# A change to a kernel

A Trainium2 kernel in raw Bass. Each change is traced through the code before it is run; then its result is given, and at the end why.

## The inputs

From the reference program:

~~~python
D_MODEL = 1024
BATCH = 1
SEQ = 512
DEPTH = 1
HEAD_DIM = 64
NORM_EPS = 1e-6
RWKV_HEADS = 8
RWKV_WIDTH = RWKV_HEADS * HEAD_DIM
LORA_DECAY = 64
LORA_AAA = 64
LORA_GATE = 128
RWKV_COLS = 3 * RWKV_WIDTH + LORA_DECAY + LORA_AAA + LORA_GATE
RWKV_SPLITS = (RWKV_WIDTH, 2 * RWKV_WIDTH, 3 * RWKV_WIDTH,
               3 * RWKV_WIDTH + LORA_DECAY, 3 * RWKV_WIDTH + LORA_DECAY + LORA_AAA)
RWKV_GN_EPS = 64e-5
CONV_WIDTH = 512
CONV_K = 3
CONV_COLS = 3 * CONV_WIDTH
ATTN_GROUPS = ((128, 1), (512, 4), (2048, 16))
HEADS_PER_GROUP = 4
ATTN_HEADS = HEADS_PER_GROUP * len(ATTN_GROUPS)
ATTN_WIDTH = ATTN_HEADS * HEAD_DIM
ATTN_COLS = 3 * ATTN_WIDTH
ATTN_OUT_WIDTH = HEADS_PER_GROUP * HEAD_DIM
ALIBI_MAX_EXP = 8.0
N_BRANCH = 3
GATE_COLS = N_BRANCH * D_MODEL
IN_COLS = RWKV_COLS + CONV_COLS + ATTN_COLS + GATE_COLS
IN_SPLITS = (RWKV_COLS, RWKV_COLS + CONV_COLS, RWKV_COLS + CONV_COLS + ATTN_COLS)
D_FF = ((8 * D_MODEL + 767) // 768) * 256
~~~

The reference program's inputs, by name, type and shape:

~~~text
x: float32 [1, 512, 1024]
norm_mix_pre: float32 [1, 1024]
norm_mix_post: float32 [1, 1024]
norm_ffn_pre: float32 [1, 1024]
norm_ffn_post: float32 [1, 1024]
w_in: float32 [1, 1024, 8704]
rwkv_mu: float32 [1, 1792]
rwkv_w0: float32 [1, 512]
rwkv_w_up: float32 [1, 64, 512]
rwkv_a0: float32 [1, 512]
rwkv_a_up: float32 [1, 64, 512]
rwkv_g_up: float32 [1, 128, 512]
rwkv_k_k: float32 [1, 512]
rwkv_k_a: float32 [1, 512]
rwkv_r_k: float32 [1, 8, 64]
rwkv_ln_w: float32 [1, 512]
rwkv_ln_b: float32 [1, 512]
conv_w: float32 [1, 3, 512]
w_branch: float32 [1, 1280, 1024]
w_out: float32 [1, 1024, 1024]
w_ffn_in: float32 [1, 1024, 5632]
w_ffn_out: float32 [1, 2816, 1024]
~~~

## The kernel

This version passes the check below. Parts that the changes do not touch are left out, as marked.

~~~python
import math
from contextlib import ExitStack
import concourse.bass as bass
from concourse import mybir
def hybrid_layer(nc, x, norm_mix_post, norm_ffn_pre, norm_ffn_post, w_in, rwkv_w_up, rwkv_a_up, rwkv_g_up,
                 rwkv_ln_w, rwkv_ln_b, w_branch, w_out, w_ffn_in, w_ffn_out, x_t, channel_params, out, spill):
    F = mybir.dt.float32
    R = mybir.dt.float32r
    I32 = mybir.dt.int32
    ALU = mybir.AluOpType
    ACT = mybir.ActivationFunctionType
    AX = mybir.AxisListType.X
    P = 128
    SEQ, D = x.shape[1], x.shape[2]
    NT = SEQ // P
    KT = D // P
    HD = 64
    RW = rwkv_ln_w.shape[1]
    NH = RW // HD
    NJ = RW // P
    CW = 512
    CJ = CW // P
    HG, NG, NK = 4, 3, 2
# ... lines 24 to 27 left out
    FT = w_ffn_out.shape[1] // P
    DFF = FT * P
    RT = 3 * NJ + 2
    GATE0 = w_in.shape[2] - 3 * D
    PROJ_T = GATE0 // P
    CONV_T = 0
# ... lines 34 to 36 left out
    NORM_EPS, GN_EPS = 1e-6, 64e-5
# ... lines 38 to 40 left out
    PITCH = SEQ + PAD
    LEVELS = 6
    SC = 256
    SLOT = KT * SC
# ... lines 45 to 47 left out
    LO_PARTS = 4
    S_REST = N_RWKV + NT * PER_T
    N_LEFT = N_WIN - S_REST
    N_MERGE, N_OUT, N_FIN, N_FOUT = D // SC, KT // 2, FT, FT // 2
# ... lines 52 to 55 left out
    S_FOUT = S_FIN + N_FIN
    N_SLOTS = S_FOUT + N_FOUT
    C_MU = 0
    C_W0 = C_MU + RT
    C_A0 = C_W0 + NJ
    C_KK = C_A0 + NJ
    C_KA = C_KK + NJ
    C_RK = C_KA + NJ
    C_CONV = C_RK + NJ
    C_PRE = C_CONV + 3 * CJ
# ... lines 66 to 74 stand in the diff
            return (4 * math.prod(shape[1:]) + 31) // 32 * 32
        def fixed(name, shape, dt=F):
            t = nc.alloc_sbuf_tensor_at(name, shape, dt, offset=top[0])
            top[0] += size(shape)
            return t
        w_raw = fixed("w_raw", [P, 2, SLOT])
        w_hi = fixed("w_hi", [P, 2, SLOT], R)
        w_lo = fixed("w_lo", [P, 2, SLOT], R)
# ... lines 83 to 88 left out
        head_rows = nc.alloc_sbuf_tensor_at("head_rows", [P, 2 * P], F, offset=top[0])
# ... lines 90 to 96 left out
        stat = fixed("stat", [P, 64])
# ... lines 98 to 100 left out
        def arena(name, shape, offset, dt=F):
# ... lines 102 to 108 left out
        AT_Q = up32(ATT_T * PITCH * 4)
        y_c, AT_TAIL = arena("y_c", [P, 2, SEQ], AT_YC)
        causal, _ = arena("causal", [P, 2, P], AT_Q)
        wide_mask, _ = arena("wide_mask", [P, LEVELS, HD], AT_Q + 4 * 2 * P)
# ... lines 113 to 119 left out
        all_ones, o = arena("all_ones", [P, P], o)
        assert o <= AT_YC
        PITCH4 = 4 * PITCH
        bias_win, _ = arena("bias_win", [P, HG, 2 * P], AT_YC)
# ... lines 124 to 132 left out
        skip_f, _ = arena("skip_f", [P, P], AT_ROWS + 4 * 2 * NJ * P)
        weights, _ = arena("weights", [P, NK, SEQ], AT_TAIL)
# ... lines 135 to 140 left out
        yb_lo, _ = arena("yb_lo", [P, CJ, PITCH], CONV_T * PITCH4, R)
# ... lines 142 to 155 left out
        wt, _ = arena("wt", [P, NH, HD], o)
        cum, o = arena("cum", [P, NJ, P], e)
        tt, _ = arena("tt", [P, NH, HD], e)
# ... lines 159 to 161 left out
        qb, _ = arena("qb", [P, NH, HD // 2], o)
        sq, o = arena("sq", [P, NJ, P], e)
        xs, _ = arena("xs", [P, NH, HD], e)
# ... lines 165 to 175 left out
        y_a, _ = arena("y_a", [P, NJ, SEQ], (o + 512 + 511) // 512 * 512)
# ... lines 177 to 185 left out
        x_in, o = arena("x_in", [P, NT, D], AT_C)
        gain_mix, o = arena("gain_mix", [P, D], o)
        x_gained, o = arena("x_gained", [P, NT, D], o)
        gain_pre, o = arena("gain_pre", [P, D], o)
        gain_both, o = arena("gain_both", [P, D], o)
        f_hi, o = arena("f_hi", [P, FT, SEQ], 0, R)
        f_lo, o = arena("f_lo", [P, FT, SEQ], o, R)
        x1, o = arena("x1", [P, NT, D], o)
        gain_ffn, o = arena("gain_ffn", [P, D], o)
        f_sig, e = arena("f_sig", [P, SEQ], o)
        f_act, e = arena("f_act", [P, SEQ], e)
        squares, _ = arena("squares", [P, D], o)
        row, _ = arena("row", [P, D], e)
        f_gate, e = arena("f_gate", [P, SEQ], e)
        f_up, e = arena("f_up", [P, SEQ], e)
        x1_wide, o = arena("x1_wide", [P, NT, D], 0)
        z_gained, o = arena("z_gained", [P, 2, D], o)
        ps = ctx.enter_context(nc.psum_tensor("ps", [P, 8, SEQ], F))
        class Signal:
            def __init__(self, name, per=1):
                self.sem, self.per = ctx.enter_context(nc.semaphore(name)), per
            def at(self, turn=0, k=0):
                return turn * self.per + k + 1
        def sem(name):
# ... lines 210 to 215 stand in the diff
        b_hi_ready, b_lo_ready, ones_ready = sem("b_hi_ready"), sem("b_lo_ready"), sem("ones_ready")
        sq_made, sq_added, sum_done = sem("sq_made"), sem("sq_added"), sem("sum_done")
        root_x_ready, rstd_x_ready, a_ready = sem("root_x_ready"), sem("rstd_x_ready"), sem("a_ready")
        ln_loaded, spilled = sem("ln_loaded"), [sem("spilled_even"), sem("spilled_odd")]
        win_loaded, dil_loaded, conv_loaded = sem("win_loaded"), sem("dil_loaded"), sem("conv_loaded")
        conv_step, scores_read = sem("conv_step"), sem("scores_read")
# ... lines 222 to 225 left out
        xin_loaded, gains_loaded, out_stored = sem("xin_loaded"), sem("gains_loaded"), sem("out_stored")
        gain_ffn_loaded = sem("gain_ffn_loaded")
        dve_chain, act_chain, pool_chain = sem("dve_chain"), sem("act_chain"), sem("pool_chain")
        ident_ready = sem("ident_ready")
        consts_ready = sem("consts_ready")
        eps_ready = sem("eps_ready")
        z_squared, x1_squared = sem("z_squared"), sem("x1_squared")
# ... lines 233 to 258 left out
        y_std, y_ready, y_turned, y_a_ready = Signal("y_std"), Signal("y_ready"), Signal("y_turned"), Signal("y_a_ready")
        state_zero = sem("state_zero")
        y_hi_ready, y_lo_ready = sem("y_hi_ready"), sem("y_lo_ready")
        att_tile_done = sem("att_tile_done")
        att_merged, pair_merged, merged_ready = sem("att_merged"), sem("pair_merged"), sem("merged_ready")
        z_tile_done, z_root, x1_ready = sem("z_tile_done"), sem("z_root"), sem("x1_ready")
# ... lines 265 to 270 stand in the diff
            return proj[:, j0:j0 + n, lo:lo + width]
        def head_of(gi, hh, which):
            rows, j = slice(HD * (hh % 2), HD * (hh % 2) + HD), hh // 2
            return proj[rows, ATT_T + which * AJ + 2 * gi + j, PAD:PAD + SEQ]
        def sort_tokens(ap):
            return ap.rearrange("p (i r) -> p r i", r=STRIDE)
# ... lines 277 to 280 left out
        def lo_of(n, q=LO_PARTS - 1):
            return n * LO_PARTS + (q + 1)
# ... lines 283 to 287 left out
        own = [slice(HD * c, HD * c + HD) for c in range(2)]
# ... lines 289 to 299 left out
        def in_scores(kind, n, k, g):
            c = P * (n + k + 1) if kind == 0 else P * (2 * n + g - 1)
            return slice(c, c + P)
# ... lines 303 to 313 left out
        top_of = lambda kind, t=slice(0, NT): small[:, 0:NK * NT * HG].rearrange("p (g t h) -> p g t h", g=NK, t=NT)[:, kind, t]
        sum_of = lambda kind, t=slice(0, NT): stat[:, 0:NK * NT * HG].rearrange("p (g t h) -> p g t h", g=NK, t=NT)[:, kind, t]
# ... lines 316 to 319 left out
        z_of = lambda t: ps[:, 2 * t:2 * t + 2].rearrange("p a b -> p (a b)")
# ... lines 321 to 327 left out
            def link(self, ins):
                self.k += 1
                ins.then_inc(self.sem, 1)
                self.eng.wait_ge(self.sem, self.turn * self.per + self.base + self.k)
# ... lines 332 to 339 left out
        def _(sp):
# ... lines 341 to 345 left out
            def load(n, parts):
                b = par(n)
                if not (isinstance(n, int) and n < 2):
                    sp.wait_ge(lo_ready, lo_of(n - 2))
                for dst, src in parts:
                    sp.dma_start(dst, src).then_inc(raw_loaded[b], 16)
# ... lines 352 to 355 left out
            sp.dma_start(params[:, 0:N_PARAMS], channel_params).then_inc(params_loaded, 16)
            xt = x_t.rearrange("(k p) t -> p k t", p=P)
            for i, (k0, k1) in enumerate(PIECES):
                sp.dma_start(x_ct[:, k0:k1], xt[:, k0:k1]).then_inc(piece_loaded[i], 16)
                sp.dma_start(half8(0)[:, k0:k1], wi[0][:, k0:k1]).then_inc(piece_loaded[i], 16)
            par.b = 1
            load(1, [(half8(1), wi[1])])
            sp.dma_start(lora_up[0:HD, :], rwkv_w_up[0]).then_inc(ups_loaded, 16)
            sp.dma_start(lora_up[HD:P, :], rwkv_a_up[0]).then_inc(ups_loaded, 16)
            sp.dma_start(g_up[:], rwkv_g_up[0]).then_inc(ups_loaded, 16)
            sp.dma_start(ln_wb[:, 0], rwkv_ln_w.broadcast_to((P, RW))).then_inc(ln_loaded, 16)
            sp.dma_start(ln_wb[:, 1], rwkv_ln_b.broadcast_to((P, RW))).then_inc(ln_loaded, 16)
            wi2 = w_in[0].rearrange("(k p) (n two c) -> n two p k c", p=P, c=SC, two=2)
            FIRST_LATE = S_REST - 3
            with sp.Fori(1, FIRST_LATE // 2, 1) as i:
# ... lines 371 to 374 left out
            sp.wait_ge(xm_ready.sem, NT)
            for b in range(2):
                sp.wait_ge(spilled[b], 16 * (3 * CJ // 4))
            sp.dma_start(cols(CONV_T, 3 * CJ), sd[:, SPILL_CONV:SPILL_CONV + 3 * CJ]).then_inc(conv_loaded, 16)
# ... lines 379 to 381 left out
            sp.wait_ge(y_ready.sem, NT)
            for b in range(2):
                sp.wait_ge(spilled[b], 16 * ((3 * CJ + 3 * AJ + 3) // 4))
            for which in range(3):
                sp.dma_start(cols(ATT_T + which * AJ, 2), sd[:, SPILL_ATT + which * AJ:SPILL_ATT + which * AJ + 2]).then_inc(win_loaded, 16)
# ... lines 387 to 389 left out
            for which in range(3):
                sp.dma_start(cols(ATT_T + which * AJ + 2, AJ - 2),
# ... lines 392 to 395 left out
            def load_gates(g):
                for br in range(2):
                    sp.dma_start(g_ab[:, g % 2, br], gate[br][:, 2 * g:2 * g + 2]).then_inc(g_ab_loaded[g % 2], 16)
# ... lines 399 to 403 left out
            sp.wait_ge(pv_done, N_PAIRS)
            sp.wait_ge(spilled[1 - last], SPILLED[1 - last])
            sp.wait_ge(spilled[last], SPILLED[last] - 16)
            sp.dma_start(g_att[:, 0:KT // 2], gate[2][:, 0:KT // 2]).then_inc(g_att_loaded[0], 16)
            sp.wait_ge(spilled[last], SPILLED[last])
            sp.dma_start(g_att[:, KT // 2:KT], gate[2][:, KT // 2:KT]).then_inc(g_att_loaded[1], 16)
            load_merge(1)
            sp.wait_ge(y_lo_ready, BT)
            load_gates(0)
            load_gates(1)
            for g in range(2, N_MERGE):
                load_merge(g)
                sp.wait_ge(pair_merged, g - 1)
# ... lines 417 to 420 left out
            sp.wait_ge(slot_used, S_OUT)
            sp.wait_ge(pair_merged, N_MERGE)
            sp.dma_start(x_in[:], x[0].rearrange("(t p) d -> p t d", p=P)).then_inc(xin_loaded, 16)
            sp.dma_start(gain_mix[:], norm_mix_post.broadcast_to((P, D))).then_inc(gains_loaded, 16)
            sp.dma_start(gain_pre[:], norm_ffn_pre.broadcast_to((P, D))).then_inc(gains_loaded, 16)
            sp.dma_start(gain_ffn[:], norm_ffn_post.broadcast_to((P, D))).then_inc(gain_ffn_loaded, 16)
            wf2 = w_ffn_in[0].rearrange("(k p) (half n two c) -> n two half p k c", p=P, c=P, half=2, two=2)
            with sp.Fori(0, N_FIN // 2, 1) as i:
                for b in range(2):
                    par.b = (S_FIN + b) % 2
                    dst = w_raw[:, par.b].rearrange("p (k half c) -> p k half c", k=KT, half=2)
                    load(i * 2 + (S_FIN + b), [(dst[:, :, 0], wf2[i, b, 0]), (dst[:, :, 1], wf2[i, b, 1])])
# ... lines 433 to 439 stand in the diff
            if i is None:
                return value
            return i * (stride // 2 * (32 if n >= S_FIN else 16)) + value
        @block.gpsimd
        def _(pool):
            g = nc.gpsimd
            ch = Chain(pool, pool_chain)
            link = ch.link
            def low(n, b):
                pool.wait_ge(hi_ready, n + 1)
                for q in range(LO_PARTS):
                    c = slice(q * SLOT // LO_PARTS, (q + 1) * SLOT // LO_PARTS)
                    g.tensor_tensor(w_lo[:, b, c], w_raw[:, b, c], w_hi[:, b, c].bitcast(F), ALU.subtract).then_inc(lo_ready, 1)
            for i, (k0, k1) in enumerate(PIECES):
                c = slice(k0 * SC, k1 * SC)
                if k1 < KT:
                    pool.wait_ge(piece_hi_ready, i + 1)
                else:
                    pool.wait_ge(hi_ready, 1)
                g.tensor_tensor(w_lo[:, 0, c], w_raw[:, 0, c], w_hi[:, 0, c].bitcast(F),
                                ALU.subtract).then_inc(piece_lo_ready if k1 < KT else lo_ready, 1 if k1 < KT else LO_PARTS)
# ... lines 461 to 468 left out
            for half in range(2):
                rows = slice(HD * half, HD * half + HD)
# ... lines 471 to 476 left out
            pool.wait_ge(lo_ready, lo_of(1))
# ... lines 478 to 491 left out
            for half in range(2):
                r = slice(HD * half, HD * half + HD)
# ... lines 494 to 512 left out
            with pool.Fori(S_REST // 2 + 1, N_SLOTS // 2, 1) as i:
# ... lines 514 to 516 left out
        def _(act):
# ... lines 518 to 520 left out
            def high(n, loaded, b):
                act.wait_ge(raw_loaded[b], loaded)
                if not (isinstance(n, int) and n < 2):
                    act.wait_ge(slot_used, n - 1)
                s.copy(w_hi[:, b], w_raw[:, b]).then_inc(hi_ready, 1)
            def root_mean_square(src, junk, c, root, squared, n, done):
                s.activation(junk, src, ACT.Square, accum_out=stat[:, c:c + 1]).then_inc(squared, 1)
                act.wait_ge(squared, n)
                s.activation(stat[:, root:root + 1], stat[:, c:c + 1], ACT.Sqrt, bias=stat[:, S_EPS:S_EPS + 1],
                             scale=1.0 / D).then_inc(done, 1)
            def z_root_of(t, turn, slots):
                if t < NT - 1:
                    act.wait_ge(z_tile_done, turn * (NT - 1) + t + 1)
                else:
                    act.wait_ge(slot_used, slots)
                root_mean_square(z_of(t), squares[:], S_Z + t, (S_SIGMA, S_Z)[turn] + t, z_squared, turn * NT + t + 1, z_root)
            def x1_root_of(t):
                act.wait_ge(x1_ready, t + 1)
                root_mean_square(x1[:, t], squares[:], S_X + t, S_X + t, x1_squared, t + 1, x1_root)
            def high_turned(t):
# ... lines 541 to 546 stand in the diff
                c = slice(k0 * SC, k1 * SC)
                s.copy(w_hi[:, 0, c], w_raw[:, 0, c]).then_inc(piece_hi_ready if k1 < KT else hi_ready, 1)
# ... lines 549 to 555 stand in the diff
                s.activation(sq_x[:, k % 2] if k else sq_sum[:], x_ct[:, k], ACT.Square).then_inc(sq_made, 1)
            high(2, raw_value(2), 0)
            act.wait_ge(eps_ready, 1)
            act.wait_ge(sum_done, 1)
            s.activation(rstd_x[:], ps[:, 6], ACT.Sqrt, bias=stat[:, S_EPS:S_EPS + 1], scale=1.0 / D).then_inc(root_x_ready, 1)
            high(3, raw_value(3), 1)
            for i in range(NT):
                if i == 2:
                    high(4, raw_value(4), 0)
                act.wait_ge(a_ready, i + 1)
                s.copy(a_hi[:, 2 * i:2 * i + 2], x_ct[:, 2 * i:2 * i + 2]).then_inc(a_hi_ready, 1)
            for n in range(5, N_RWKV + 2):
                high(n, raw_value(n), n % 2)
            beside = spill[0:2 * NT * PER_T].rearrange("(i k two) p s -> i k p two s", k=PER_T, two=2)
            def rwkv(T):
                def need(sig_, k=0):
                    act.wait_ge(sig_.sem, sig_.at(T, k))
                def next_high(turn, k):
                    n = N_RWKV + k + 2
                    high(turn * PER_T + n, raw_value(n, turn, PER_T), n % 2)
                def evacuate(q):
# ... lines 577 to 582 left out
                    else:
                        act.wait_ge(slot_used, T * PER_T + (N_RWKV + k + 1))
                    tile = T * 2 * PER_T + q - 3 * CJ
                    if 0 <= tile < 3 * AJ and tile % AJ >= 2:
                        s.copy(spill_buf[:, b, half].rearrange("p (r i) -> p r i", r=STRIDE),
                               sort_tokens(ps[:, 6 + half])).then_inc(spill_copied, 1)
                    else:
                        s.copy(spill_buf[:, b, half], ps[:, 6 + half]).then_inc(spill_copied, 1)
# ... lines 591 to 602 left out
                s.activation(sq[:], kk[:], ACT.Square).then_inc(sq_ready.sem, 1)
# ... lines 604 to 606 left out
                s.copy(g_tok[:], ps[:, 2].rearrange("p (h c) -> p h c", h=NH)).then_inc(g_ready.sem, 1)
                need(ssq_ready)
                s.activation(sq[:], sq[:], ACT.Sqrt).then_inc(norm_ready.sem, 1)
# ... lines 610 to 613 left out
                s.activation(ep[:], cum[:], ACT.Exp, scale=-DECAY)
                s.activation(prev[:], prev[:], ACT.Exp, scale=-DECAY)
                s.activation(cum[:], cum[:], ACT.Exp, scale=DECAY).then_inc(exps_ready.sem, 1)
# ... lines 617 to 619 left out
                for c in range(2):
                    s.copy(bk_tok[:, c], ps[:, 4 + c].rearrange("p (h c) -> p h c", h=NJ))
                for c in range(2):
                    last = s.copy(uv[own[c], c], ps[own[c], 0].rearrange("p (h c) -> p h c", h=NH))
# ... lines 624 to 627 left out
                s.copy(by_bank(wt[:]), ps[:, 3:5, 0:2 * P].rearrange("p a (h t) -> p a h t", t=HD)).then_inc(w_ready.sem, 1)
                for c in range(2):
                    r = other[c]
                    need(x_done, c)
                    s.copy(xs[r], ps[r, 4 + c].rearrange("p (h v) -> p h v", h=NH)).then_inc(x_ready.sem, 1)
                    need(u_done, c)
                    s.copy(uv[r, c], ps[r, 1].rearrange("p (h v) -> p h v", h=NH)).then_inc(u_ready.sem, 1)
# ... lines 635 to 638 left out
                s.activation(y2[:], y1[:], ACT.Square).then_inc(y_sq.sem, 1)
                need(y_var)
                s.activation(small[:, 48:48 + NH], small[:, 48:48 + NH], ACT.Sqrt).then_inc(y_std.sem, 1)
# ... lines 642 to 647 left out
                dst = y_a[:].rearrange("p j (t c) -> p j t c", c=P)
                s.copy(dst[:, :, T], ps[:, 5].rearrange("p (j c) -> p j c", j=NJ)).then_inc(y_a_ready.sem, 1)
# ... lines 650 to 656 left out
            def keep(i):
# ... lines 658 to 662 left out
                else:
                    act.wait_ge(slot_used, n + 1)
                s.copy(spill_buf[:, b, half], ps[:, LEFT_BANK[i]]).then_inc(spill_copied, 1)
# ... lines 666 to 671 left out
            def exponents(u):
                kind, hh = u // HG, u % HG
                act.wait_ge(scores_max, u + 1)
                for t in range(NT):
                    c = slice(2 * P * t + (P if kind == 0 and t == 0 else 0), 2 * P * (t + 1))
                    last = s.activation(p_buf[:, u % 4, c], p_buf[:, u % 4, c], ACT.Exp, bias=less_top(u)[:, t:t + 1],
                                        accum_out=sum_of(kind, t)[:, hh:hh + 1])
                last.then_inc(probs_ready, 1)
            def turned_copy(u):
# ... lines 681 to 684 left out
                s.copy(pt_buf[:, u % 2, 0:n], ps[:, 4:6].rearrange("p a b -> p (a b)")[:, 0:n]).then_inc(probs_t_ready, 1)
            act.wait_ge(conv_step, 5)
            act.wait_ge(y_a_ready.sem, NT)
            for t in range(2 * NJ):
                s.copy(y_hi(t), y_part(t)).then_inc(y_hi_ready, 1)
# ... lines 690 to 716 left out
            def gate_att(part):
                act.wait_ge(g_att_loaded[part], 16)
                c = slice(part * half, part * half + half)
# ... lines 720 to 726 left out
            for t in range(2 * NJ, BT):
                act.wait_ge(y_c_ready, t - 2 * NJ + 1)
                s.copy(y_hi(t), y_part(t)).then_inc(y_hi_ready, 1)
            gate_att(1)
            high(S_MERGE[1], raw_value(S_MERGE[1]), S_MERGE[1] % 2)
            gates(0)
            high(S_MERGE[2], raw_value(S_MERGE[2]), S_MERGE[2] % 2)
            gates(1)
            for g in range(N_MERGE):
                if g > 0:
                    n = S_MERGE[g] + 2
                    high(n, raw_value(n), n % 2)
                act.wait_ge(pair_merged, g + 1)
                s.copy(a_hi[:, 2 * g:2 * g + 2], merged[:, 2 * g:2 * g + 2]).then_inc(merged_ready, 1)
                if g + 2 < N_MERGE:
                    gates(g + 2)
            for m in range(N_OUT - 2):
                high(S_OUT + m + 2, raw_value(S_OUT + m + 2), (S_OUT + m) % 2)
            z_root_of(0, 0, S_FIN)
            z_root_of(1, 0, S_FIN)
            high_turned(0)
            high(S_FIN, raw_value(S_FIN), S_FIN % 2)
            high_turned(1)
            z_root_of(2, 0, S_FIN)
            z_root_of(3, 0, S_FIN)
            high_turned(2)
            high(S_FIN + 1, raw_value(S_FIN + 1), (S_FIN + 1) % 2)
# ... lines 754 to 756 left out
            def ffn_in(i):
                for b in range(2):
# ... lines 759 to 761 left out
                    high(n + S_FIN + 2, raw_value(S_FIN + 2 + b, i) if not isinstance(i, int) else raw_value(S_FIN + 2 + b + 2 * i),
                         (S_FIN + b) % 2)
                    act.wait_ge(f_act_ready, n + 1)
                    dst = f_hi[:].rearrange("p (n two) t -> p n two t", two=2)
                    s.copy(dst[:, i, b], f_act[:]).then_inc(f_hi_ready, 1)
            with act.Fori(0, N_FIN // 2 - 1, 1) as i:
                ffn_in(i)
# ... lines 769 to 791 stand in the diff
            link(v.tensor_scalar(params[:, C_OMKA:C_OMKA + NJ], params[:, C_KA:C_KA + NJ], -1.0, 1.0, ALU.mult, ALU.add))
            pre = [params[:, C_PRE + k:C_PRE + k + 1] for k in range(KT)]
            for k in range(KT):
# ... lines 795 to 803 stand in the diff
                if k >= 2:
                    dve.wait_ge(sq_added, k - 1)
                v.tensor_tensor(sq_sum[:], sq_sum[:], sq_x[:, k % 2], ALU.add).then_inc(sq_added, 1)
            dve.wait_ge(root_x_ready, 1)
            v.reciprocal(rstd_x[:], rstd_x[:]).then_inc(rstd_x_ready, 1)
            dve.wait_ge(rstd_x_ready, 1)
            def unscaled_out(n):
                dve.wait_ge(slot_used, n + 1)
# ... lines 812 to 814 left out
            def low_part(i):
                dve.wait_ge(a_hi_ready, i + 1)
                k = slice(2 * i, 2 * i + 2)
                v.tensor_tensor(a_lo[:, k], x_ct[:, k], a_hi[:, k].bitcast(F), ALU.subtract).then_inc(a_lo_ready, 1)
            MIXED_AFTER = {N_UNSCALED: (0, 6), N_UNSCALED + 1: (6, RT - 2), N_RWKV - 1: (RT - 2, RT)}
            def mix_tokens(T, j0, j1):
                js = slice(j0, j1)
                now = proj[:, js, PAD:PITCH].rearrange("p j (t c) -> p j t c", c=P)[:, :, T]
                before = proj[:, js, PAD - 1:PITCH - 1].rearrange("p j (t c) -> p j t c", c=P)[:, :, T]
                link(v.tensor_tensor(xm[:, js], before, now, ALU.subtract))
                link(v.tensor_tensor(xm[:, js], xm[:, js], over(params[:, C_MU + j0:C_MU + j1], (P, j1 - j0, P)), ALU.mult))
                return v.tensor_tensor(xm[:, js], xm[:, js], now, ALU.add)
            slope = [2.0 ** (-8.0 * (a + 1) / (HG * NG)) for a in range(HG * NG)]
            def window_bias():
# ... lines 829 to 833 left out
                for hh in range(HG):
                    last = v.scalar_tensor_tensor(out=bias_win[:, hh], in0=dist_f[:], scalar=-slope[hh],
                                                  in1=mask_f[:], op0=ALU.mult, op1=ALU.add)
                link(last)
            def dilated_bias():
# ... lines 839 to 845 left out
                for gi in range(1, NG):
                    mask = ahead_f if DILATION[gi] == STRIDE else skip_f
                    for hh in range(HG):
                        last = v.scalar_tensor_tensor(out=bias_dil[:, hh, (gi - 1) * P:gi * P], in0=step_f[:],
                                                      scalar=-STRIDE * slope[gi * HG + hh], in1=mask[:],
                                                      op0=ALU.mult, op1=ALU.add)
# ... lines 852 to 864 left out
            for n in range(N_UNSCALED, N_RWKV):
                dve.wait_ge(slot_used, n + 1)
# ... lines 867 to 903 left out
            def rwkv(T):
# ... lines 905 to 914 left out
                v.tensor_tensor(sig[:, 1], ps[:, 1].rearrange("p (j t) -> p j t", j=NJ), par(C_A0), ALU.add).then_inc(z_ready.sem, 1)
# ... lines 916 to 921 left out
                v.tensor_tensor(prev[:], cum[:], sig[:, 0], ALU.subtract).then_inc(sums_run.sem, 1)
# ... lines 923 to 958 left out
                for lv in range(LEVELS):
# ... lines 960 to 968 left out
                    dst = first_half[lv](tt[:])
                    if lv == 0:
                        need(q_ready, 0)
                        hn = "p h n b -> p (h n) b"
                        add = qb[:].rearrange("p h (n b) -> p h n b", b=1).rearrange(hn)
                        dst = dst.rearrange(hn)
                    else:
                        need(t_done, lv - 1)
                        add = ps[:, 1:4:2, 0:P].rearrange("p a (m b) -> p a m b", b=1 << lv)
                        dst = dst.rearrange("p (a h) n b -> p a (h n) b", a=2)
                    v.tensor_tensor(dst, dst, add, ALU.add).then_inc(t_ready.sem, 1)
# ... lines 980 to 1005 left out
                v.tensor_scalar(small[:, 48:48 + NH], small[:, 48:48 + NH], 1.0 / HD, GN_EPS, ALU.mult, ALU.add).then_inc(y_var.sem, 1)
# ... lines 1007 to 1059 left out
            def low_parts(t0, t1):
                for t in range(t0, t1):
                    dve.wait_ge(y_hi_ready, t + 1)
                    v.tensor_tensor(y_lo(t), y_part(t), y_hi(t).bitcast(F), ALU.subtract).then_inc(y_lo_ready, 1)
# ... lines 1064 to 1082 left out
            v.tensor_tensor(token_blocks(weights[row4, 1]), unsort(ps[row4, 1]), token_blocks(top4),
                            ALU.subtract).then_inc(mix_max, 1)
# ... lines 1085 to 1092 left out
            for j in range(2):
# ... lines 1094 to 1097 left out
                v.tensor_tensor(y_c[:, j], y_c[:, j], term, ALU.add).then_inc(y_c_ready, 1)
            dve.wait_ge(y_c_ready, 2)
            low_parts(2 * NJ, BT)
            for k in range(KT):
# ... lines 1102 to 1104 left out
                else:
                    dve.wait_ge(slot_used, S_ATT + 1)
                v.tensor_tensor(merged[:, k], ps[:, k % 4], g_att[:, k], ALU.mult).then_inc(att_merged, 1)
            dve.wait_ge(att_merged, KT)
            for g in range(N_MERGE):
                dve.wait_ge(slot_used, S_MERGE[g] + 1)
# ... lines 1111 to 1120 left out
                v.tensor_tensor(a_lo[:, 2 * g:2 * g + 2], pair, a_hi[:, 2 * g:2 * g + 2].bitcast(F), ALU.subtract).then_inc(a_lo_ready, 1)
# ... lines 1122 to 1128 left out
            sigma = lambda t: stat[:, S_SIGMA + t:S_SIGMA + t + 1]
            z_rstd = lambda t: stat[:, S_Z + t:S_Z + t + 1]
            x_root = lambda t: stat[:, S_X + t:S_X + t + 1]
            def z_with_gains(t):
                dve.wait_ge(z_squared, t + 1)
                link(v.tensor_tensor(z_gained[:, t % 2], z_of(t), gain_both[:], ALU.mult))
            def widened(t):
                dve.wait_ge(z_root, t + 1)
                for half in range(2):
                    c = slice(half * SEQ, (half + 1) * SEQ)
                    v.scalar_tensor_tensor(out=x1_wide[:, t, c], in0=x_gained[:, t, c], scalar=sigma(t), in1=z_gained[:, t % 2, c],
                                           op0=ALU.mult, op1=ALU.add).then_inc(wide_ready, 1)
            def low_turned(t):
                for half in range(2):
                    dve.wait_ge(h_hi_ready, 2 * t + half + 1)
                    c = slice(t * P, (t + 1) * P)
                    k = slice(4 * half, 4 * half + 4)
                    v.tensor_tensor(a_lo[:, k, c], turned_half(t, half), a_hi[:, k, c].bitcast(F), ALU.subtract).then_inc(h_lo_ready, 1)
            def z_to_x1(t):
                link(v.tensor_tensor(x1[:, t], z_of(t), gain_mix[:], ALU.mult))
            def x1_of(t):
                link(v.reciprocal(z_rstd(t), sigma(t)))
                v.scalar_tensor_tensor(out=x1[:, t], in0=x1[:, t], scalar=z_rstd(t), in1=x_in[:, t],
                                       op0=ALU.mult, op1=ALU.add).then_inc(x1_ready, 1)
# ... lines 1153 to 1172 left out
            for t in range(NT):
                dve.wait_ge(x1_root, t + 1)
                link(v.tensor_tensor(x_root(t), x_root(t), sigma(t), ALU.mult))
                link(v.reciprocal(x_root(t), x_root(t)))
# ... lines 1177 to 1179 left out
            def ffn_in(i):
                for b in range(2):
                    n = i * 2 + b
                    bank = (S_FIN + b) % 2 * 2
                    dve.wait_ge(slot_used, n + S_FIN + 1)
# ... lines 1185 to 1191 left out
                    lo_ = f_lo[:].rearrange("p (n two) t -> p n two t", two=2)
                    hi_ = f_hi[:].rearrange("p (n two) t -> p n two t", two=2)
                    v.tensor_tensor(lo_[:, i, b], f_act[:], hi_[:, i, b].bitcast(F), ALU.subtract).then_inc(f_lo_ready, 1)
                    dve.wait_ge(f_lo_ready, n + 1)
            ch.loop(2)
            with dve.Fori(0, N_FIN // 2, 1) as i:
                ch.begin(i)
# ... lines 1199 to 1206 stand in the diff
            def three(dst, w0, w1, a0, a1, first, last):
                t_.matmul(dst, w0, a0, start=first, stop=False)
                t_.matmul(dst, w0, a1, start=False, stop=False)
                return t_.matmul(dst, w1, a0, start=False, stop=last)
            def part_ready(n, q):
                pe.wait_ge(lo_ready, lo_of(n, q))
            def by_channel(n, b, bank, ahi, alo, col_tiles=(0, 1)):
                wh = w_hi[:, b].rearrange("p (k c) -> p k c", k=KT)
                wl = w_lo[:, b].rearrange("p (k c) -> p k c", k=KT)
                for m in col_tiles:
                    c = slice(m * P, (m + 1) * P)
                    for k in range(KT):
                        if m == 0 and k % 2 == 0:
                            part_ready(n, k // 2)
                        last = three(ps[:, bank + m], wh[:, k, c], wl[:, k, c], ahi[:, k], alo[:, k], k == 0, k == KT - 1)
                return last
            def by_token(n, b, ahi, alo, first, final, t, ks=(0, 1), ready=False):
                wh = w_hi[:, b].rearrange("p (k c) -> p k c", k=2)
                wl = w_lo[:, b].rearrange("p (k c) -> p k c", k=2)
                s_ = slice(t * P, (t + 1) * P)
                for k in ks:
                    for half in range(2):
                        if not ready:
                            part_ready(n, 2 * k + half)
                        c = slice(half * SEQ, (half + 1) * SEQ)
                        last = three(ps[:, 2 * t + half], ahi(k)[:, s_], alo(k)[:, s_], wh[:, k, c], wl[:, k, c],
                                     first and k == 0, final and k == 1)
                return last
            def turn_wide(t):
                for half in range(2):
                    pe.wait_ge(wide_ready, 2 * t + half + 1)
                    if t >= 2:
                        pe.wait_ge(h_lo_ready, (0, 0, 1, 5)[t] + half)
                    for k in range(KT // 2):
# ... lines 1241 to 1246 stand in the diff
                    pe.wait_ge(piece_lo_ready, i + 1)
                else:
                    pe.wait_ge(lo_ready, lo_of(0))
                for k in range(k0, k1):
                    pe.wait_ge(b_lo_ready, k + 1)
                    for m in range(2):
                        c = slice(m * P, (m + 1) * P)
# ... lines 1254 to 1260 stand in the diff
            for n in range(2, N_RWKV):
                if n >= 3:
                    pe.wait_ge(proj_out, n - 2)
                if n == N_UNSCALED:
                    pe.wait_ge(a_lo_ready, NT)
                ahi, alo = (b_hi, b_lo) if n < N_UNSCALED else (a_hi, a_lo)
                by_channel(n, n % 2, 2 * (n % 3), ahi, alo).then_inc(slot_used, 1)
            pe.wait_ge(consts_ready, 1)
            pe.wait_ge(ups_loaded, 48)
            def rwkv(T):
                def need(sig_, k=0):
                    pe.wait_ge(sig_.sem, sig_.at(T, k))
                def heads(t, h):
                    r = slice(HD * (h % 2), HD * (h % 2) + HD)
# ... lines 1275 to 1278 left out
                def fill_steps(count):
                    for _ in range(count):
# ... lines 1281 to 1288 left out
                        w = (w_lo if step == 2 else w_hi)[:, b].rearrange("p (k c) -> p k c", k=KT)
                        a = (a_lo if step == 1 else a_hi)[:, kt]
                        last = t_.matmul(ps[:, 6 + half], w[:, kt, half * P:(half + 1) * P], a,
                                         start=(kt == 0 and step == 0), stop=(kt == KT - 1 and step == 2))
                        if kt == KT - 1 and step == 2:
                            last.then_inc(slot_used if half else first_tile, 1)
                def fill(count):
                    fill_steps(3 * count)
                def loras(turn):
                    pe.wait_ge(lora_ready.sem, lora_ready.at(turn))
                    for j in range(NJ):
                        c = slice(j * P, (j + 1) * P)
                        for half in range(2):
                            last = t_.matmul(ps[:, half, c], lora_up[own[half], c], xm[own[half], RT - 2], start=True, stop=True)
                    last.then_inc(z_done.sem, 1)
                def gate(turn):
                    pe.wait_ge(gate_ready.sem, gate_ready.at(turn))
                    t_.matmul(ps[:, 2], xm[:, RT - 1], g_up[:], start=True, stop=True).then_inc(g_done.sem, 1)
# ... lines 1307 to 1313 left out
                t_.matmul(ps[:, 3], head_ones[:], sq[:].rearrange("p j t -> p (j t)"), start=True, stop=True).then_inc(ssq_done.sem, 1)
                fill(28 if T == 0 else 34)
                need(ops_ready)
                for dst, src in ((4, bkd[:, :, 0:P]), (5, bkd[:, :, P:2 * P]), (0, xm[:, 2 * NJ:3 * NJ])):
                    for j in range(NJ):
                        last = t_.transpose(ps[:, dst, j * P:(j + 1) * P], src[:, j], ident[:])
                last.then_inc(toks_done.sem, 1)
                need(g_ready)
                for j in range(NJ):
# ... lines 1323 to 1325 left out
                    for c in range(2):
                        for h in (2 * j, 2 * j + 1):
                            col = j % 2 * 2 * P + c * P
                            last = t_.matmul(ps[:, mt_bank(h), col:col + P], heads(bkd, h)[:, c * P:(c + 1) * P],
# ... lines 1330 to 1334 left out
                for j in range(NJ):
                    last = t_.matmul(ps[:, 5, 2 * j:2 * j + 2], rk[:, j], head_ones[:, ::HD], start=True, stop=True)
# ... lines 1337 to 1406 left out
            def fill_left(count):
                for _ in range(count):
# ... lines 1409 to 1423 left out
                    if kt == KT - 1 and step == 2:
                        last.then_inc(slot_used if half else first_tile, 1)
# ... lines 1426 to 1431 left out
            def scores(p):
# ... lines 1433 to 1435 left out
                for n in range(NT):
                    for gi in ((0,) if kind == 0 else (1, 2)):
                        for e in range(2):
# ... lines 1439 to 1442 left out
                            dst = ps[:, 2 * e + c0 // SEQ, c0 % SEQ:c0 % SEQ + width]
# ... lines 1444 to 1512 left out
            def merge(g, pieces):
                b = S_MERGE[g] % 2
                wh = w_hi[:, b].rearrange("p (k c) -> p k c", k=KT)
                wl = w_lo[:, b].rearrange("p (k c) -> p k c", k=KT)
# ... lines 1517 to 1535 left out
            merge(0, MERGE[2:]).then_inc(slot_used, 1)
            b = S_ATT % 2
            wh = w_hi[:, b].rearrange("p (k c) -> p k c", k=2)
            wl = w_lo[:, b].rearrange("p (k c) -> p k c", k=2)
            pe.wait_ge(y_lo_ready, BT)
            for m in range(KT):
                c = slice(m * P, (m + 1) * P)
                if m >= 4:
                    pe.wait_ge(att_merged, m - 3)
                for k in range(2):
                    if m % 4 == 0:
                        part_ready(S_ATT, 2 * k + m // 4)
                    last = three(ps[:, m % 4], wh[:, k, c], wl[:, k, c], y_hi(2 * NJ + k), y_lo(2 * NJ + k), k == 0, k == 1)
                last.then_inc(att_tile_done if m < KT - 1 else slot_used, 1)
            for g in range(1, N_MERGE):
# ... lines 1551 to 1554 left out
                merge(g, MERGE).then_inc(slot_used, 1)
# ... lines 1556 to 1559 left out
            for m in range(N_OUT - 2):
# ... lines 1561 to 1565 left out
                last.then_inc(slot_used, 1)
# ... lines 1567 to 1571 left out
            out_unit(m, 0).then_inc(z_tile_done, 1)
            out_unit(m - 1, 2)
            out_unit(m, 1).then_inc(z_tile_done, 1)
            turn_wide(0)
            out_unit(m - 1, 3).then_inc(slot_used, 1)
            out_unit(m, 2, (0,))
            turn_wide(1)
            out_unit(m, 2, (1,)).then_inc(z_tile_done, 1)
            out_unit(m, 3).then_inc(slot_used, 1)
            def first_ffn(tokens, col, ks):
                b = S_FIN % 2
                wh = w_hi[:, b].rearrange("p (k c) -> p k c", k=KT)
                wl = w_lo[:, b].rearrange("p (k c) -> p k c", k=KT)
                c = slice(col * P, (col + 1) * P)
                for k in ks:
                    if tokens.start == 0 and col == 0 and k % 2 == 0:
                        part_ready(S_FIN, k // 2)
                    last = three(ps[:, 2 * b + col, tokens], wh[:, k, c], wl[:, k, c], a_hi[:, k, tokens], a_lo[:, k, tokens],
                                 k == 0, k == KT - 1)
                return last
            early, late = slice(0, 2 * P), slice(2 * P, SEQ)
# ... lines 1593 to 1601 left out
            first_ffn(late, 1, range(KT)).then_inc(slot_used, 1)
# ... lines 1603 to 1605 left out
            for t in range(NT):
                last = t_.matmul(ps[:, 4, t * P:(t + 1) * P], row_ones, row_diag[:, t], start=True, stop=True)
            last.then_inc(rows_spread, 1)
            by_channel(n, par, 2 * par, a_hi, a_lo, (1,)).then_inc(slot_used, 1)
            def ffn_in(i):
                for b in range(2):
                    n = i * 2 + b
                    pe.wait_ge(f_read, n - 1)
                    par = (S_FIN + b) % 2
                    by_channel(n + S_FIN, par, 2 * par, a_hi, a_lo).then_inc(slot_used, 1)
            with pe.Fori(1, N_FIN // 2, 1) as i:
# ... lines 1617 to 1630 stand in the diff
        "w_branch", "w_out", "w_ffn_in", "w_ffn_out", "x_t", "channel_params"]
_PARAMS = ["rwkv_mu", "rwkv_w0", "rwkv_a0", "rwkv_k_k", "rwkv_k_a", "rwkv_r_k", "conv_w", "norm_mix_pre", "norm_ffn_pre"]
def kernel(**inputs):
    import numpy as _np
    import concourse.bacc as _bacc
    from concourse.bass_utils import run_bass_kernel_spmd as _run
# ... lines 1637 to 1651 left out
~~~

## The check

Each version is built for the chip and then run in the instruction-level simulator with its race detector on. The run must end, and the outputs must be finite and agree with the reference within bounds. A version can fail by a data race, a semaphore race, a deadlock, NaN or inf, wrong values, a read of memory that it has not written, or a refusal by the build. The simulator fills memory that was never written with NaN and refuses most reads of bytes that still belong to an earlier tile.

## Change 1, to the kernel above

~~~diff
--- before.py
+++ after.py
@@ -66,9 +66,11 @@
     C_FPRE = C_PRE + KT
     N_PARAMS = C_FPRE + KT
     N_UNSCALED = 4
+    N_WARM = 20
     PIECES = [(0, 1), (1, 2), (2, 4), (4, 6), (6, KT)]
     C_OMKA = 64
     S_X, S_SIGMA, S_Z, S_EPS, S_SCRAP = 0, 8, 16, 60, 56
+    S_HALF = 57
     with ExitStack() as ctx:
         top = [(nc.sbuf_base + 127) // 128 * 128]
         def size(shape):
@@ -210,6 +212,7 @@
             return ctx.enter_context(nc.semaphore(name))
         raw_loaded = [sem("raw_loaded_even"), sem("raw_loaded_odd")]
         hi_ready, lo_ready, slot_used = sem("hi_ready"), sem("lo_ready"), sem("slot_used")
+        second_hi_ready = sem("second_hi_ready")
         piece_loaded = [sem(f"piece_loaded_{i}") for i in range(len(PIECES))]
         params_loaded, ups_loaded = sem("params_loaded"), sem("ups_loaded")
         piece_hi_ready, piece_lo_ready = sem("piece_hi_ready"), sem("piece_lo_ready")
@@ -265,6 +268,8 @@
         f_gate_ready, f_read = sem("f_gate_ready"), sem("f_read")
         silu_sig, f_act_ready, f_hi_ready, f_lo_ready = sem("silu_sig"), sem("f_act_ready"), sem("f_hi_ready"), sem("f_lo_ready")
         row_ready = sem("row_ready")
+        last_half_done, last_half_squared, half_bias_ready = sem("last_half_done"), sem("last_half_squared"), sem("half_bias_ready")
+        half_row_ready = sem("half_row_ready")
         SPILLED = [16 * sum(1 for n in range(N_RWKV, N_WIN) if (n - N_RWKV) % 2 == b) for b in range(2)]
         block = ctx.enter_context(nc.Block())
         def cols(j0, n=1, lo=PAD, width=SEQ):
@@ -433,7 +438,9 @@
             for m in range(N_FOUT):
                 par.b = (S_FOUT + m) % 2
                 load(S_FOUT + m, [(half2(par.b), wd[m])])
-            sp.wait_ge(out_stored, 16 * NT)
+            sp.wait_ge(half_row_ready, 1)
+            sp.dma_start(out[0].rearrange("(t p) d -> t p d", p=P)[NT - 1, :, 0:SEQ], x1[:, NT - 1, 0:SEQ]).then_inc(out_stored, 16)
+            sp.wait_ge(out_stored, 16 * (NT + 1))
         def raw_value(n, i=None, stride=2):
             extra = sum(1 for m in range(S_FIN, min(n + 1, S_FOUT)) if m % 2 == n % 2)
             value = 16 * (n // 2 + n % 2 + extra)
@@ -541,6 +548,8 @@
                 for half in range(2):
                     act.wait_ge(turned, 2 * t + half + 1)
                     s.copy(a_hi[:, 4 * half:4 * half + 4, t * P:(t + 1) * P], turned_half(t, half)).then_inc(h_hi_ready, 1)
+            act.wait_ge(eps_ready, 1)
+            s.activation(stat[:, S_SCRAP:S_SCRAP + 1], stat[:, S_EPS:S_EPS + 1], ACT.Copy)
             act.wait_ge(params_loaded, 16)
             for i, (k0, k1) in enumerate(PIECES):
                 act.wait_ge(piece_loaded[i], 32)
@@ -549,7 +558,10 @@
                 for k in range(k0, k1):
                     s.activation(b_hi[:, k], x_ct[:, k], ACT.Copy,
                                  scale=params[:, C_PRE + k:C_PRE + k + 1]).then_inc(b_hi_ready, 1)
-            high(1, raw_value(1), 1)
+            act.wait_ge(raw_loaded[1], raw_value(1))
+            for q in range(LO_PARTS):
+                c = slice(q * SLOT // LO_PARTS, (q + 1) * SLOT // LO_PARTS)
+                s.copy(w_hi[:, 1, c], w_raw[:, 1, c]).then_inc(second_hi_ready if q < LO_PARTS - 1 else hi_ready, 1)
             for k in range(KT):
                 if k >= 3:
                     act.wait_ge(sq_added, k - 2)
@@ -769,23 +781,32 @@
             ffn_in(N_FIN // 2 - 1)
             for m in range(N_FOUT - 2):
                 high(S_FOUT + m + 2, raw_value(S_FOUT + m + 2), (S_FOUT + m) % 2)
-            for t in range(NT + 1):
-                if t < NT:
-                    z_root_of(t, 1, N_SLOTS)
+            s.activation(stat[:, S_SCRAP:S_SCRAP + 1], stat[:, S_EPS:S_EPS + 1], ACT.Sqrt)
+            rows_out = out[0].rearrange("(t p) d -> t p d", p=P)
+            for t in range(NT - 1):
+                z_root_of(t, 1, N_SLOTS)
                 if t > 0:
                     act.wait_ge(row_ready, t)
-                    act.dma_start(out[0].rearrange("(t p) d -> t p d", p=P)[t - 1], x1[:, t - 1]).then_inc(out_stored, 16)
+                    act.dma_start(rows_out[t - 1], x1[:, t - 1]).then_inc(out_stored, 16)
+            t = NT - 1
+            act.wait_ge(last_half_done, 1)
+            s.activation(squares[:, 0:SEQ], ps[:, 2 * t], ACT.Square, accum_out=stat[:, S_Z + t:S_Z + t + 1]).then_inc(last_half_squared, 1)
+            act.wait_ge(slot_used, N_SLOTS)
+            s.activation(squares[:, SEQ:D], ps[:, 2 * t + 1], ACT.Square,
+                         accum_out=stat[:, S_HALF:S_HALF + 1]).then_inc(last_half_squared, 1)
+            act.wait_ge(last_half_squared, 2)
+            act.wait_ge(half_bias_ready, 1)
+            s.activation(stat[:, S_Z + t:S_Z + t + 1], stat[:, S_HALF:S_HALF + 1], ACT.Sqrt, bias=stat[:, S_HALF + 1:S_HALF + 2],
+                         scale=1.0 / D).then_inc(z_root, 1)
+            act.wait_ge(row_ready, t)
+            act.dma_start(rows_out[t - 1], x1[:, t - 1]).then_inc(out_stored, 16)
+            act.wait_ge(half_row_ready, 2)
+            act.dma_start(rows_out[t, :, SEQ:D], x1[:, t, SEQ:D]).then_inc(out_stored, 16)
         @block.vector
         def _(dve):
             v = nc.vector
             ch = Chain(dve, dve_chain)
             link = ch.link
-            def add_normed(t, xin, gain, dst, done):
-                dve.wait_ge(z_root, NT + t + 1)
-                link(v.reciprocal(stat[:, S_Z + t:S_Z + t + 1], stat[:, S_Z + t:S_Z + t + 1]))
-                link(v.scalar_tensor_tensor(out=row[:], in0=z_of(t), scalar=stat[:, S_Z + t:S_Z + t + 1], in1=gain[:],
-                                            op0=ALU.mult, op1=ALU.mult))
-                v.tensor_tensor(dst[:, t], xin[:, t], row[:], ALU.add).then_inc(done, 1)
             v.memset(stat[:, S_EPS:S_EPS + 1], NORM_EPS).then_inc(eps_ready, 1)
             v.memset(all_ones[:], 1.0).then_inc(ones_ready, 1)
             dve.wait_ge(params_loaded, 16)
@@ -795,9 +816,14 @@
                 dve.wait_ge(b_hi_ready, k + 1)
                 v.scalar_tensor_tensor(out=b_lo[:, k], in0=x_ct[:, k], scalar=pre[k], in1=b_hi[:, k].bitcast(F),
                                        op0=ALU.mult, op1=ALU.subtract).then_inc(b_lo_ready, 1)
-            dve.wait_ge(hi_ready, 2)
             dve.wait_ge(lo_ready, lo_of(0))
-            v.tensor_tensor(w_lo[:, 1], w_raw[:, 1], w_hi[:, 1].bitcast(F), ALU.subtract).then_inc(lo_ready, LO_PARTS)
+            for q in range(LO_PARTS):
+                if q < LO_PARTS - 1:
+                    dve.wait_ge(second_hi_ready, q + 1)
+                else:
+                    dve.wait_ge(hi_ready, 2)
+                c = slice(q * SLOT // LO_PARTS, (q + 1) * SLOT // LO_PARTS)
+                v.tensor_tensor(w_lo[:, 1, c], w_raw[:, 1, c], w_hi[:, 1, c].bitcast(F), ALU.subtract).then_inc(lo_ready, 1)
             link(v.memset(proj[:, 0:RT, 0:PAD], 0.0))
             for k in range(1, KT):
                 dve.wait_ge(sq_made, k + 1)
@@ -1199,8 +1225,26 @@
                 ffn_in(i)
             ch.end(N_FIN // 2)
             dve.wait_ge(gain_ffn_loaded, 16)
-            for t in range(NT):
-                add_normed(t, x1, gain_ffn, x1, row_ready)
+            for t in range(NT - 1):
+                dve.wait_ge(z_tile_done, NT - 1 + t + 1)
+                link(v.tensor_tensor(row[:], z_of(t), gain_ffn[:], ALU.mult))
+                dve.wait_ge(z_root, NT + t + 1)
+                link(v.reciprocal(z_rstd(t), z_rstd(t)))
+                v.scalar_tensor_tensor(out=x1[:, t], in0=row[:], scalar=z_rstd(t), in1=x1[:, t], op0=ALU.mult,
+                                       op1=ALU.add).then_inc(row_ready, 1)
+            t = NT - 1
+            halves = [slice(0, SEQ), slice(SEQ, D)]
+            dve.wait_ge(last_half_done, 1)
+            v.tensor_tensor(row[:, halves[0]], ps[:, 2 * t], gain_ffn[:, halves[0]], ALU.mult)
+            dve.wait_ge(last_half_squared, 1)
+            v.tensor_scalar(stat[:, S_HALF + 1:S_HALF + 2], z_rstd(t), 1.0 / D, NORM_EPS, ALU.mult, ALU.add).then_inc(half_bias_ready, 1)
+            dve.wait_ge(slot_used, N_SLOTS)
+            link(v.tensor_tensor(row[:, halves[1]], ps[:, 2 * t + 1], gain_ffn[:, halves[1]], ALU.mult))
+            dve.wait_ge(z_root, 2 * NT)
+            link(v.reciprocal(z_rstd(t), z_rstd(t)))
+            for c in halves:
+                v.scalar_tensor_tensor(out=x1[:, t, c], in0=row[:, c], scalar=z_rstd(t), in1=x1[:, t, c], op0=ALU.mult,
+                                       op1=ALU.add).then_inc(half_row_ready, 1)
         @block.tensor
         def _(pe):
             t_ = nc.tensor
@@ -1241,6 +1285,9 @@
                         c = slice((4 * half + k) * P, (4 * half + k + 1) * P)
                         last = t_.transpose(ps[:, turn_bank(t, half), k * P:(k + 1) * P], x1_wide[:, t, c], ident[:])
                     last.then_inc(turned, 1)
+            pe.wait_ge(ones_ready, 1)
+            for _ in range(N_WARM):
+                t_.matmul(ps[:, 7, 0:P], all_ones[:], all_ones[:], start=True, stop=True)
             wh, wl = [w[:, 0].rearrange("p (k c) -> p k c", k=KT) for w in (w_hi, w_lo)]
             for i, (k0, k1) in enumerate(PIECES):
                 if k1 < KT:
@@ -1254,7 +1301,6 @@
                         last = three(ps[:, m], wh[:, k, c], wl[:, k, c], b_hi[:, k], b_lo[:, k], k == 0, k == KT - 1)
             last.then_inc(slot_used, 1)
             by_channel(1, 1, 2, b_hi, b_lo, (0,))
-            pe.wait_ge(ones_ready, 1)
             pe.wait_ge(sq_added, KT - 1)
             t_.matmul(ps[:, 6], all_ones[:], sq_sum[:], start=True, stop=True).then_inc(sum_done, 1)
             by_channel(1, 1, 2, b_hi, b_lo, (1,)).then_inc(slot_used, 1)
@@ -1617,14 +1663,30 @@
                 ffn_in(i)
             pe.wait_ge(f_read, N_FIN - 1)
             last_pair = (S_FOUT - 1) % 2
+            def last_tile():
+                b = (N_SLOTS - 1) % 2
+                wh = w_hi[:, b].rearrange("p (k c) -> p k c", k=2)
+                wl = w_lo[:, b].rearrange("p (k c) -> p k c", k=2)
+                s_ = slice((NT - 1) * P, NT * P)
+                for half in range(2):
+                    c = slice(half * SEQ, (half + 1) * SEQ)
+                    for k in range(2):
+                        f = FT - 2 + k
+                        last = three(ps[:, 2 * (NT - 1) + half], f_hi[:, f, s_], f_lo[:, f, s_], wh[:, k, c], wl[:, k, c], False, k == 1)
+                    if half == 0:
+                        last.then_inc(last_half_done, 1)
+                return last
             for m in range(N_FOUT):
                 pe.wait_ge(f_lo_ready, 2 * m + 2)
                 for i, t in enumerate((2, 3, 1 - last_pair, last_pair) if m == 0 else range(NT)):
                     if m == 0 and t == last_pair:
                         pe.wait_ge(f_read, N_FIN)
+                    if m == N_FOUT - 1 and t == NT - 1:
+                        last = last_tile()
+                        continue
                     last = by_token(S_FOUT + m, (S_FOUT + m) % 2, lambda k: f_hi[:, 2 * m + k], lambda k: f_lo[:, 2 * m + k],
                                     m == 0, m == N_FOUT - 1, t, ready=i > 0)
-                    if m == N_FOUT - 1 and t < NT - 1:
+                    if m == N_FOUT - 1:
                         last.then_inc(z_tile_done, 1)
                 last.then_inc(slot_used, 1)
 _INS = ["x", "norm_mix_post", "norm_ffn_pre", "norm_ffn_post", "w_in", "rwkv_w_up", "rwkv_a_up", "rwkv_g_up", "rwkv_ln_w", "rwkv_ln_b",
~~~

### Trace

1. The diff, in order.
   - Constants: `N_WARM = 20` and `S_HALF = 57`, so `stat` columns 57 and 58 are used.
   - Semaphores: `second_hi_ready`, `last_half_done`, `last_half_squared`, `half_bias_ready` and `half_row_ready`.
   - SP: a store of half of row block 3, and a final wait at `16 * (NT + 1)`.
   - ACT start: a Copy from `S_EPS` into `S_SCRAP`. `high(1)` becomes four quarter copies.
   - ACT end: a scratch Sqrt, a loop over three tiles, and the last tile in halves (PSUM banks 6 and 7).
   - DVE: `add_normed` is removed, the slot-1 low part is split in four, and the final tail is rewritten.
   - PE: 20 warm matmuls into bank 7, `ones_ready` waited earlier, and `last_tile()` for the last output tile.

2. Scratch activations. The Copy reads column 60, which DVE's memset fills; `act.wait_ge(eps_ready, 1)` stands before it. It writes column 56. The tail Sqrt reads column 60 again, far behind that wait. `sum_of` covers only columns 0 to 31 (NK·NT·HG = 2·4·4 = 32), so 56 to 58 are clear of it. No printed line uses 57 or 58 elsewhere.

3. Quarter copies of slot 1. With KT = 8 and SC = 256, SLOT = 2048 and a quarter is 512 columns, which is two k values.
   - `second_hi_ready` reaches 1, 2, 3, and the fourth copy raises `hi_ready` from 1 to 2. DVE waits for 1, 2, 3 and then `hi_ready` 2, so each `w_hi` quarter is written before it is read.
   - The removed `high(1)` carried one wait, on `raw_loaded[1]`; the new code keeps it. For n < 2 it had no `slot_used` wait.
   - `lo_ready`: DVE still waits for `lo_of(0)` = 4, then adds 1 four times, giving 5, 6, 7, 8. Formerly one +4 gave 8. PE's `part_ready(1, k // 2)` waits for 5 + k // 2, exactly the quarter holding k and k + 1. Pool's printed `lo_of(1)` = 8 wait keeps its later increments behind these. The count closes.

4. Warm matmuls. `all_ones` is filled by the memset that raises `ones_ready`, which PE now waits for first. The output is bank 7, columns 0 to 127, `start=True`, read by nobody under this use. The later sum matmul into bank 6 still has `ones_ready` behind it on the same queue. Later groups in bank 7 open with their own `start`, as the fill at `ps[:, 6 + half]` shows. Nothing remains here.

5. `last_tile()`. For m = N_FOUT − 1 and t = 3 the slot is N_SLOTS − 1, the same parity as S_FOUT + m, and f = FT − 2 + k equals 2m + k. Bank 6 receives k = 0 and 1, with `last_half_done` on its final matmul; bank 7 follows, and its final matmul takes `slot_used` after the `continue`. Weights are ready because tile 0 waited for all the parts. `start=False` adds to sums opened at m = 0. `z_tile_done` gets three increments, for t = 0, 1, 2; with three from the earlier stage it reaches 4, 5, 6, which DVE's `NT - 1 + t + 1` and ACT's `turn * (NT - 1) + t + 1` both expect.

6. Last-tile scalars. ACT's first Square puts its sum in column 19 and raises `last_half_squared` to 1. DVE waits for 1, writes column 58 and raises `half_bias_ready`. ACT's second Square fills column 57; ACT waits for 2 and for the bias, then overwrites column 19 with the root. The wait on `half_bias_ready` closes the overwrite against DVE's read. The value is sqrt(s1/D + s0/D + eps), which is right. `z_root` counts 4 + 3 + 1 = 8 = 2·NT.

7. `row` and stores. Does the first half of `row`, not linked, land before its read? The linked product of half 1 is a later DVE instruction waited for; `link(last)` in `window_bias` likewise covers earlier writes on that queue. `row` shares bytes with `f_gate` and `f_up`, but `z_tile_done` comes after PE waited for every `f_lo_ready`. Each `x1` row is stored after `row_ready` 1, 2, 3; the halves after `half_row_ready` 1 and 2. `out_stored` totals 3 + 1 + 1 = 5 stores, 80, which SP waits for. No cycle appears: ACT's wait for `row_ready` t needs only `z_root` of tile t − 1.

8. Who else reads the PSUM banks in the tail? The removed `add_normed` began with `dve.wait_ge(z_root, NT + t + 1)`, and only then read `z_of(t)`. `z_root` comes after ACT's Square of the same banks, since ACT waits for `squared` before its Sqrt. The new tail reads:
   `dve.wait_ge(z_tile_done, NT - 1 + t + 1)` then `link(v.tensor_tensor(row[:], z_of(t), gain_ffn[:], ALU.mult))`.
   ACT meanwhile runs `act.wait_ge(z_tile_done, turn * (NT - 1) + t + 1)` and then Square on `z_of(t)`. At t = 0 both wait for 4 and both read banks 0 and 1 on all 128 partitions. At t = 1 both wait for 5, banks 2 and 3. DVE's `z_root` wait now stands after its read.

9. Is there another line that orders them? ACT's next wait on DVE is `row_ready`, after the Square. DVE's last wait before its read is `gain_ffn_loaded`, a DMA. No semaphore connects the pair. The same holds at t = 3: ACT's Square of `ps[:, 2 * t]` and DVE's product both start from `last_half_done` 1, on bank 6, and both read bank 7 from `slot_used` N_SLOTS. The earlier `z_with_gains` has `dve.wait_ge(z_squared, t + 1)` before reading `z_of(t)`, precisely this ordering.

10. Both accesses are reads, so no value depends on their order. The Trainium skill's page "PSUM — Partial Sum Buffer", however, states that ScalarE reading with VectorE reading on one bank and quadrant collides, is not arbitrated, and returns wrong data. The overlap is not marginal: both engines are released by the same increment and each reads 1024 columns. Whether the detector counts two reads as a conflict is not settled by any printed line.

11. Weighing. Counts, roots, stores and quarter splits close. The one open fault is the unordered pair of PSUM reads by ACT and DVE, first at tile 0 of the tail and likely on every schedule. The forecast is a PSUM bank conflict; the remaining chance of passing is that of a check that ignores two reads.

Verdict before the run: it fails with a data race (chance of passing: 42 in 100).

### Result

The version failed with a data race.

~~~text
PsumBankConflict: PSUM bank conflict (core 0): Activation READ(ps) and the earlier DVE READ(ps) both use PSUM bank 0, partitions 0-31, and nothing orders them: the earlier instruction is DVE instruction #618 and engine Activation is only synchronized with DVE instructions through #617.
Prior Instruction I-2289 : DVE TensorTensor wait:S[z_tile_done]>=4 out=[dt.float32@row_144_set:[[1024, 128], [1, 1024]]] in=[dt.float32@ps_set:[[4096, 128], [1, 1024]], dt.float32@gain_ffn_140_set:[[1024, 128], [1, 1024]]] op=AluOpType.mult  update:S[dve_chain]++1
Current Instruction I-1229 : ACT Activation wait:S[z_tile_done]>=4 out=[dt.float32@squares_143_set:[[1024, 128], [1, 1024]], dt.float32@stat_64_set+16:[[64, 128], [1, 1]]] in=[dt.float32@ps_set:[[4096, 128], [1, 1024]], 0, 1, 0] func=ActivationFunctionType.Square  update:S[z_squared]++1
~~~

## Trying a fix

Steps 8 and 9 found it: DVE #618 and ACT's Square both start at `z_tile_done` 4 on bank 0, and ACT knows DVE only through #617. Every tail product needs to follow its Square: `z_squared` for tiles 0 to 2, `last_half_squared` 1 and 2 for banks 6 and 7.

~~~diff
--- before.py
+++ after.py
@@ -1227,5 +1227,5 @@
             dve.wait_ge(gain_ffn_loaded, 16)
             for t in range(NT - 1):
-                dve.wait_ge(z_tile_done, NT - 1 + t + 1)
+                dve.wait_ge(z_squared, NT + t + 1)
                 link(v.tensor_tensor(row[:], z_of(t), gain_ffn[:], ALU.mult))
                 dve.wait_ge(z_root, NT + t + 1)
@@ -1235,9 +1235,8 @@
             t = NT - 1
             halves = [slice(0, SEQ), slice(SEQ, D)]
-            dve.wait_ge(last_half_done, 1)
+            dve.wait_ge(last_half_squared, 1)
             v.tensor_tensor(row[:, halves[0]], ps[:, 2 * t], gain_ffn[:, halves[0]], ALU.mult)
-            dve.wait_ge(last_half_squared, 1)
             v.tensor_scalar(stat[:, S_HALF + 1:S_HALF + 2], z_rstd(t), 1.0 / D, NORM_EPS, ALU.mult, ALU.add).then_inc(half_bias_ready, 1)
-            dve.wait_ge(slot_used, N_SLOTS)
+            dve.wait_ge(last_half_squared, 2)
             link(v.tensor_tensor(row[:, halves[1]], ps[:, 2 * t + 1], gain_ffn[:, halves[1]], ALU.mult))
             dve.wait_ge(z_root, 2 * NT)
~~~

`z_squared` gets four increments in turn 0 and reaches 5, 6, 7 at tiles 0 to 2, as DVE now waits. The Squares themselves wait for PE, so the matmuls stay ordered before DVE. No cycle forms: both last-tile Squares precede ACT's wait for `half_bias_ready`, and DVE raises that after count 1. The main risk is a later fault the first hid, such as a left-out use of `stat` columns 57 and 58 or the reuse of `row`. Chance of passing: 87 in 100.

The patched version failed with a data race.

~~~text
RaceCondition: Single-core race (core 0)
WRITE(row_144) without proper synchronization with prior op READ(row_144) which is DVE instruction #620, but this WRITE is only synchronized with DVE instructions through #619.
Prior Instruction I-2294 : DVE TensorScalarPtr wait:S[dve_chain]>=190 out=[dt.float32@x1_139_set:[[4096, 128], [1, 1024]]] in=[dt.float32@row_144_set:[[1024, 128], [1, 1024]], dt.float32@stat_64_set+16:[[64, 128], [1, 1]], dt.float32@x1_139_set:[[4096, 128], [1, 1024]]] op0=AluOpType.mult reverse0=False op1=AluOpType.add reverse1=False apply_transpose=False is_tensor_scalar_addr=False is_scalar_tensor_tensor=True is_tensor_tensor_scan=False negate_second_output=False  update:S[row_ready]++1
[cut]
~~~

### A second try, on top of the first

The bank conflict is gone, so the first cause held; a second fault that it hid now shows. DVE #618 is tile 0's product into `row`, #619 its linked reciprocal, #620 the `scalar_tensor_tensor` that reads `row` and raises `row_ready`. Tile 1's product then writes `row` after waiting only for `z_squared`, so it knows DVE through #619; the message is cut, but names that write of `row_144`. The removed `add_normed` linked a reciprocal after its last read of `row`, before the next write; the change moved the product in front of it. A repair has to wait for each read before the next write, for tiles 1 and 2 and for the first half of tile 3. One wait on `row_ready` at `t + 1` inside the loop serves all three.

~~~diff
--- before.py
+++ after.py
@@ -1233,4 +1233,5 @@
                 v.scalar_tensor_tensor(out=x1[:, t], in0=row[:], scalar=z_rstd(t), in1=x1[:, t], op0=ALU.mult,
                                        op1=ALU.add).then_inc(row_ready, 1)
+                dve.wait_ge(row_ready, t + 1)
             t = NT - 1
             halves = [slice(0, SEQ), slice(SEQ, D)]
~~~

`row_ready` gets 1, 2, 3 from the instructions just issued, so DVE's new waits are always met and tie in all earlier DVE work. In the last tile the halves of `row` are disjoint, and the linked second product covers the unlinked first one and the read of column 19 before the reciprocal overwrites it. ACT's Squares write disjoint halves. What remains is a fault in the last-tile stores or scalars, not yet reached by the check. Chance of passing: 88 in 100.

The patched version passed the check.

The run confirms both orders together: each tail product after its Square, and each write of `row` after its last reader. The second message as printed shows the write of `row_144` but not its instruction; that it is tile 1's product follows from the code. The patched version was not run on a chip, and no run tested singly the three waits that the first try put in. It cures both faults and keeps the halves, the split stores and the warm matmuls. It gives up the overlap of DVE's product with ACT's Square of the same banks; the product can still run beside the root.

## Why change 1 failed

The deciding rule is that two reads of one PSUM bank and quadrant by different engines must be ordered. The check enforces it, as the message shows, and the Trainium skill's page "PSUM — Partial Sum Buffer" measures ScalarE-read with VectorE-read as `PSUM_COLLISION`, with colliding readers mostly getting wrong data. Before the change the `z_root` wait protected these lines: ACT waited on `squared` before its root. A chip would be harmed if the two overlap, which one shared increment makes likely; not run.

The second fault's rule is that program order on one engine does not count as order for a write after a read of the same bytes: the check asks for a wait that covers the reader, such as one on the reader or on a later compute instruction of that engine, or for an explicit drain. The old loop had one in `link(v.reciprocal(...))`, which waited for an instruction issued after the add that read `row`. The runs show that the check asks for this order; whether a chip would overwrite `row` too early without it was not tested.

The trace in hindsight. Step 8 decided the first fault. Step 9 is false in its words. It says "DVE's last wait before its read is `gain_ffn_loaded`, a DMA"; at t = 0 the last is `z_tile_done` 4, from PE, as step 8 quotes and the message prints. The conclusion stands, since neither wait orders DVE against ACT. The result settles step 10's doubt: the detector does count two reads as a conflict.

Step 11's "one open fault" was one too few. Step 7 asked about `row` only within one tile and left unasked the next tile's product overwriting it with no wait on the earlier tile's reader. The run of the first try reported that pair, and the patched version waits for `row_ready`.

To carry over. When a change starts a PSUM read earlier by replacing its wait with the producer's signal, list the other engine's accesses to the same bank, reads included, that the old wait had ordered. Check also that each write to a reused scratch row still comes after a wait that covers its previous reader, such as one on the reader or on a later compute instruction of that reader's engine, or after an explicit drain.
